# A change to a kernel

A Trainium2 kernel in Tile. Each change is traced through the code before it is run; then its result is given, and at the end why.

## The inputs

From the reference program:

~~~python
D_MODEL = 1024
BATCH = 1
SEQ = 512
DEPTH = 4
N_MIXERS = 3
N_HYENA = (DEPTH + 2) // 3
N_ATTN = (DEPTH + 1) // 3
N_POOL = DEPTH // 3
EPS = 1e-6
HY_ORDER = 2
HY_SHORT = 3
HY_EMB = 33
HY_BANDS = (HY_EMB - 1) // 2
HY_FW = 64
HY_INNER = 2
HY_TARGET = 1e-2
HY_FAST_PCT = 0.3
HY_SLOW_PCT = 1.5
HY_MIN_DECAY = math.log(HY_TARGET) / HY_SLOW_PCT
HY_MAX_DECAY = math.log(HY_TARGET) / HY_FAST_PCT
HEAD_DIM = 64
N_HEADS = D_MODEL // HEAD_DIM
N_KV = N_HEADS // 4
GROUP = N_HEADS // N_KV
WINDOW = 128
BLOCK = 128
REL_BUCKETS = 32
REL_MAX_DIST = 128
POOL_WINDOWS = (2, 4, 8, 16)
POOL_GROUP = D_MODEL // len(POOL_WINDOWS)
D_FF = -(-8 * D_MODEL // (3 * 256)) * 256
kernel_name = 'hybrid_hyena_swa_pool_encoder'
~~~

The reference program's inputs, by name, type and shape:

~~~text
x: float32 [1, 512, 1024]
norm_mix: float32 [4, 1024]
norm_ffn: float32 [4, 1024]
hy_w_in: float32 [2, 1024, 3072]
hy_b_in: float32 [2, 3072]
hy_conv_w: float32 [2, 3, 3072]
hy_conv_b: float32 [2, 3072]
hy_f_w1: float32 [2, 33, 64]
hy_f_b1: float32 [2, 64]
hy_f_wi: float32 [2, 2, 64, 64]
hy_f_bi: float32 [2, 2, 64]
hy_f_w3: float32 [2, 64, 4096]
hy_f_freq: float32 [2, 64]
hy_f_bias: float32 [2, 2, 1024]
hy_w_out: float32 [2, 1024, 1024]
hy_b_out: float32 [2, 1024]
at_w_qkv: float32 [1, 1024, 1536]
at_q_gain: float32 [1, 64]
at_k_gain: float32 [1, 64]
at_sink: float32 [1, 16]
at_w_o: float32 [1, 1024, 1024]
rel_table: float32 [32, 16]
pl_w: float32 [1, 4, 256, 256]
pl_b: float32 [1, 1024]
pl_scale: float32 [1, 1024]
ff_w_gate: float32 [4, 1024, 2816]
ff_w_up: float32 [4, 1024, 2816]
ff_w_down: float32 [4, 2816, 1024]
~~~

## The kernel

This version passes the check below. Parts that the changes do not touch are left out, as marked.

~~~python
import math
from contextlib import ExitStack
import numpy as np
import concourse.bass as bass
import concourse.tile as tile
from concourse import mybir
from concourse.masks import make_identity
F32 = mybir.dt.float32
F32R = mybir.dt.float32r
AF = mybir.ActivationFunctionType
ALU = mybir.AluOpType
AX = mybir.AxisListType
PSUM = bass.MemoryType.PSUM
DRAM = bass.MemoryType.DRAM
P = 128
D = 1024
KD = D // P
L = 512
R = 4
DEPTH = 4
FF = 2816
NF = FF // P
EPS = 1e-6
NB = L // P
NH = 16
HD = 64
NKV = 4
GS = 256
NG = D // GS
HY_EMB = 33
FW = 64
PW = P + 16
NEG = -1e30
WB = (2, 5)
UB = 8
WIDE = [[(1, 1)], [(1, 1)]]
FP = 6000
FA = 100
PI = math.pi
PI_DOWN = 3.1415925
MAGIC = 1.5 * 2.0 ** 23
TURN = (6.28125, 1.93500518798828125e-3, 3.0199159795074593e-07)
def pool_cols(n):
    return max(0, n * P - 8), min(L, n * P + P + 8)
def constants():
    f32 = np.float32
    c = {}
    f = np.arange(P)
    s = np.arange(P)
    fwd = np.zeros((P, 2, R, P))
    inv = np.zeros((P, R, 2, P))
    for r in range(R):
        n = ((2 * f[None, :] + 1) * (4 * s[:, None] + r)) % 2048
        a = n * (PI / 1024)
        fwd[:, 0, r] = np.cos(a)
        fwd[:, 1, r] = np.sin(a)
        inv[:, r, 0] = np.cos(a).T / 512
        inv[:, r, 1] = np.sin(a).T / 512
    c["dft_fwd"] = fwd.astype(f32)
    c["dft_inv"] = inv.astype(f32)
    c["dft_neg"] = np.stack([-fwd[:, 0, 2], -fwd[:, 1, 1], -fwd[:, 1, 2], -fwd[:, 0, 3]], 1).astype(f32)
    cc = np.arange(L)
    tpm = 4 * (cc % P) + cc // P
    bands = (HY_EMB - 1) // 2
    t = (np.arange(L, dtype=f32) / f32(L - 1)).astype(f32)
    ft = np.linspace(1e-4, bands - 1, bands).astype(f32)
    ang = (f32(2.0 * PI / L) * np.arange(L, dtype=f32))[:, None] * ft[None, :]
    z = np.concatenate([t[:, None], np.cos(ang), -np.sin(ang)], axis=1).astype(f32)
    c["zfeat"] = np.ascontiguousarray(z[tpm].T)
    d0, d1 = math.log(1e-2) / 1.5, math.log(1e-2) / 0.3
    deltas = np.abs(np.linspace(d0, d1, D).astype(f32))
    dec = np.exp((-t[:, None] * deltas[None, :]).astype(f32)).astype(f32)
    c["decay"] = np.ascontiguousarray(dec.reshape(P, R, D))
    rel = np.arange(4 * P) - (2 * P - 1)
    n = np.abs(rel)
    nf = np.maximum(n, 1).astype(f32)
    large = 8 + (np.log(nf / f32(8)) / f32(math.log(128 / 8)) * f32(8)).astype(np.int32)
    large = np.minimum(large, 15)
    buck = np.where(rel > 0, 16, 0) + np.where(n < 8, n, large)
    oh = np.zeros((33, 4 * P), f32)
    near = n <= P
    oh[buck[near], np.nonzero(near)[0]] = 1.0
    oh[32, ~near] = NEG
    c["bonehot"] = oh
    pb = np.zeros((P, 4, NB, PW))
    for g, w in enumerate((2, 4, 8, 16)):
        r = w // 2
        tt = np.arange(L)
        cnt = np.minimum(tt + r + 1, L) - np.maximum(tt - r, 0)
        m = (np.abs(tt[:, None] - tt[None, :]) <= r) / cnt[None, :] - np.eye(L)
        for n in range(NB):
            lo, hi = pool_cols(n)
            pb[:, g, n, :hi - lo] = m[n * P:(n + 1) * P, lo:hi]
    c["poolband"] = pb.astype(f32)
    return c
class Kernel:
    def __init__(self, ctx, tc, t, stages=None):
        self.ctx, self.tc, self.nc, self.t = ctx, tc, tc.nc, t
        self.n = 0
        self.stages = stages
        self.rn, self.kd, self.bias = {}, {}, {}
        self.pending = None
        self.hh, self.ready = {}, False
    def nm(self, s):
        self.n += 1
        return f"{s}_{self.n}"
    def tl(self, pool, shape, tag, dt=F32, bufs=None):
        kw = {} if bufs is None else {"bufs": bufs}
        return pool.tile(shape, dt, tag=tag, name=self.nm(tag), **kw)
    def setup(self):
        ctx, tc, nc = self.ctx, self.tc, self.nc
        self.per = per = ctx.enter_context(tc.tile_pool(name="per", bufs=1))
        self.wp = ctx.enter_context(tc.tile_pool(name="wp", bufs=2))
        self.wk = ctx.enter_context(tc.tile_pool(name="wk", bufs=2))
        self.mm = ctx.enter_context(tc.tile_pool(name="mm", bufs=4, space=PSUM))
        self.aux = ctx.enter_context(tc.tile_pool(name="aux", bufs=2, space=PSUM))
        self.dr = ctx.enter_context(tc.tile_pool(name="dr", bufs=1, space=DRAM))
        self.x = [self.tl(per, [P, L], f"x{k}") for k in range(KD)]
        self.ghs = self.tl(per, [P, KD, L], "ghs", F32R)
        self.gls = self.tl(per, [P, KD, L], "gls", F32R)
        self.gh = [self.ghs[:, k] for k in range(KD)]
        self.gl = [self.gls[:, k] for k in range(KD)]
        self.ident = self.tl(per, [P, P], "ident")
        with self.tc.high_priority(offset=10000):
            make_identity(nc, self.ident)
        self.ones = self.tl(per, [P, 1], "ones")
        nc.gpsimd.memset(self.ones, 1.0)
        self.mean1 = self.tl(per, [P, 1], "mean1")
        nc.gpsimd.memset(self.mean1, 1.0 / D)
    def load_x(self):
        nc, t = self.nc, self.t
        with self.tc.tile_pool(name="xin", bufs=1) as xp:
            with self.tc.high_priority(offset=20000):
                xs = [self.tl(xp, [P, R, L], f"xs{h}") for h in range(2)]
                for h in range(2):
                    nc.sync.dma_start(xs[h], t["x"][0].rearrange("(s r) d -> s r d", r=R)[:, :, h * L:(h + 1) * L])
                for k in range(KD):
                    ps = self.tl(self.mm, [P, L], "mm")
                    for r in range(R):
                        nc.tensor.transpose(ps[:, r * P:(r + 1) * P], xs[k // 4][:, r, k % 4 * P:(k % 4 + 1) * P],
                                            self.ident)
                    nc.scalar.copy(self.x[k], ps)
            self.load_vectors(xp)
    def load_vectors(self, xp):
        nc, t, per = self.nc, self.t, self.per
        def table(parts, name, eng=nc.sync):
            rows = sum(a.shape[0] for a in parts)
            stg = self.tl(xp, [P, P], f"s{name}")
            o = 0
            for a in parts:
                eng.dma_start(stg[o:o + a.shape[0]], a)
                o += a.shape[0]
            ps = self.tl(self.mm, [P, L], "mm")
            nc.tensor.transpose(ps[:, :rows], stg[:rows], self.ident[:rows, :rows])
            out = self.tl(per, [P, rows], name)
            nc.scalar.copy(out, ps[:, :rows])
            return out
        v = lambda a: a.rearrange("a (k p) -> (a k) p", p=P)
        with self.tc.high_priority(offset=15000):
# ... lines 160 to 162 left out
        self.g_mix = lambda i, k: va[:, 8 * i + k:8 * i + k + 1]
        self.g_ffn = lambda i, k: va[:, 32 + 8 * i + k:33 + 8 * i + k]
        self.pl_b = va[:, 64:72]
        self.pl_s = va[:, 72:80]
# ... lines 167 to 177 left out
        nc.scalar.mul(self.gq, self.gq, HD ** -0.5)
    def wload(self, w, k0, nk, c0, ncols):
        nc = self.nc
        with self.tc.high_priority(offset=10000):
            raw = self.tl(self.wp, [P, nk, ncols], "raw", bufs=WB[0])
            nc.sync.dma_start(raw, w[k0 * P:(k0 + nk) * P, c0:c0 + ncols].rearrange("(k p) c -> p k c", p=P))
            parts = []
            step = min(nk, 512 // ncols)
            for k in range(0, nk, step):
                hi = self.tl(self.wp, [P, step, ncols], "hi", F32R, bufs=WB[1])
                lo = self.tl(self.wp, [P, step, ncols], "lo", F32R, bufs=WB[1])
                nc.scalar.copy(hi, raw[:, k:k + step])
                nc.vector.tensor_tensor(lo, raw[:, k:k + step], hi.bitcast(F32), op=ALU.subtract)
                parts += [(hi[:, q], lo[:, q]) for q in range(step)]
        return parts
    def mm3(self, ps, ah, al, bh, bl, first, last):
        mm = self.nc.tensor.matmul
        mm(ps, ah, bh, start=first, stop=False)
        mm(ps, ah, bl, start=False, stop=False)
        mm(ps, al, bh, start=False, stop=last)
    def rstd_col(self, order, adder, room):
        nc = self.nc
        ssq = self.tl(self.wk, [P, L], "ssq", bufs=1)
        for k in range(KD):
            if k == 0:
                nc.scalar.activation(ssq, order(self.x[0]), AF.Square)
            else:
                sq = self.tl(self.wk, [P, L], "sq")
                nc.scalar.activation(sq, order(self.x[k]), AF.Square)
                adder.tensor_tensor(ssq, ssq, sq, op=ALU.add)
        ps = self.tl(room, [P, L], room.name)
        for r in range(R):
            nc.tensor.matmul(ps[:, r:r + 1], ssq[:, r * P:(r + 1) * P], self.mean1, start=True, stop=True)
        return self.rsqrt(ps[:, 0:R], [P, R], self.wk)
    def rsqrt(self, ps, shape, pool):
        nc = self.nc
        v, s, r, q = (self.tl(pool, shape, f"rs_{c}") for c in "vsrq")
        nc.vector.tensor_scalar(v, ps, EPS, None, op0=ALU.add)
        nc.scalar.activation(s, v, AF.Sqrt)
        nc.vector.reciprocal(r, s)
        nc.vector.tensor_tensor(q, r, r, op=ALU.mult)
        nc.vector.tensor_tensor(q, q, v, op=ALU.mult)
        nc.vector.tensor_scalar(q, q, -0.5, 1.5, op0=ALU.mult, op1=ALU.add)
        nc.vector.tensor_tensor(r, r, q, op=ALU.mult)
        return r
    @staticmethod
    def natural(a):
        return a.rearrange("p (r s) -> p s r", r=R)
    def rstd_row(self, adder):
        nc = self.nc
        rc = self.rstd_col(lambda a: a, adder, self.mm)
        ps = self.tl(self.mm, [P, L], "mm")
        for r in range(R):
            nc.tensor.matmul(ps[:, r * P:(r + 1) * P], rc[:, r:r + 1].broadcast_to([P, P]), self.ident,
                             start=True, stop=True)
        row = self.tl(self.wk, [P, L], "rstd", bufs=1)
        nc.scalar.copy(row, ps)
        return row
    def gx_split(self, g):
        nc = self.nc
        for k in range(KD):
            nc.scalar.activation(self.gh[k], self.x[k], AF.Copy, scale=g(k))
            nc.vector.scalar_tensor_tensor(self.gl[k], self.x[k], g(k), self.gh[k].bitcast(F32),
                                           op0=ALU.mult, op1=ALU.subtract)
    def ffn(self, i, last):
        nc, t = self.nc, self.t
        wg, wu, wd = t["ff_w_gate"][i], t["ff_w_up"][i], t["ff_w_down"][i]
        self.gx_split(lambda k: self.g_ffn(i, k))
        with self.tc.tile_pool(name=f"ffn{i}", bufs=2) as fp, self.tc.tile_pool(name=f"side{i}", bufs=1) as sp:
            side = self.early(sp)
            hh, hl = [], []
            for j in range(0, NF, 2):
                g = [self.tl(self.mm, [P, L], "mm") for _ in range(2)]
                u2 = self.tl(self.aux, [P, 2, L], "aux")
                u = [u2[:, 0], u2[:, 1]]
                for w, ps in ((wg, g), (wu, u)):
                    for k0 in (0, 4):
                        ws = self.wload(w, k0, 4, j * P, 2 * P)
                        for k in range(4):
                            for e in range(2):
                                c = slice(e * P, (e + 1) * P)
                                self.mm3(ps[e], ws[k][0][:, c], ws[k][1][:, c], self.gh[k0 + k], self.gl[k0 + k],
                                         k0 + k == 0, k0 + k == KD - 1)
                if j == 0:
                    rstd = self.rstd_row(nc.vector)
                else:
                    next(side, None)
                for e in range(2):
                    t1 = self.tl(fp, [P, L], "t1")
                    nc.vector.tensor_tensor(t1, g[e], rstd, op=ALU.mult)
                    nc.scalar.activation(t1, t1, AF.Silu)
                    t2 = self.tl(fp, [P, L], "t2")
                    nc.vector.tensor_tensor(t2, u[e], rstd, op=ALU.mult)
                    nc.vector.tensor_tensor(t2, t1, t2, op=ALU.mult)
                    a = self.tl(fp, [P, L], f"hh{j + e}", F32R, bufs=1)
                    b = self.tl(fp, [P, L], f"hl{j + e}", F32R, bufs=1)
                    nc.scalar.copy(a, t2)
                    nc.vector.tensor_tensor(b, t2, a.bitcast(F32), op=ALU.subtract)
                    hh.append(a)
                    hl.append(b)
            for half in range(2):
                if half == 0:
                    ps = [self.tl(self.mm, [P, L], "mm") for _ in range(4)]
                else:
                    p2 = [self.tl(self.aux, [P, 2, L], "aux") for _ in range(2)]
                    ps = [p2[0][:, 0], p2[0][:, 1], p2[1][:, 0], p2[1][:, 1]]
                for k0 in range(0, NF, 2):
                    ws = self.wload(wd, k0, 2, half * L, L)
                    for k in range(2):
                        for j in range(4):
                            c = slice(j * P, (j + 1) * P)
                            a, b = hh[k0 + k], hl[k0 + k]
                            st, sp = k0 + k == 0, k0 + k == NF - 1
                            if last:
                                self.mm3(ps[j], a[:, c], b[:, c], *ws[k], st, sp)
                            else:
                                self.mm3(ps[j], ws[k][0][:, c], ws[k][1][:, c], a, b, st, sp)
                if not last:
                    for j in range(4):
                        xk = self.x[4 * half + j]
                        nc.vector.tensor_tensor(xk, ps[j], xk, op=ALU.add)
                else:
                    self.store(fp, half, ps)
    def store(self, fp, half, ps):
        nc = self.nc
        ov = self.t["out"][0].rearrange("(s r) d -> s r d", r=R)
        for r in range(R):
            if half == 0:
                pt = self.tl(self.aux, [P, 2, L], "aux")[:, 0]
            else:
                pt = self.tl(self.mm, [P, L], "mm")
            for j in range(4):
# ... lines 310 to 315 left out
    def sine(self, fp, ps, b, fr, m):
        nc = self.nc
        a = self.tl(fp, [m, L], "sa")
        nc.vector.tensor_scalar(a, ps, b, fr, op0=ALU.add, op1=ALU.mult)
# ... lines 320 to 327 left out
        return h
    def filter_features(self, fp, hp, room, s):
        nc, t = self.nc, self.t
        zf = self.tl(fp, [HY_EMB, L], "zf")
# ... lines 332 to 354 left out
        lo = slice(FW, P)
# ... lines 356 to 360 left out
        c0 = o * D + q * GS
# ... lines 362 to 395 left out
    def filter_norm(self, fp, o, rn, ab, mx, fb):
        nc = self.nc
        n = GS // P
        pn = self.tl(self.aux, [P, 2, L], "aux")
        for k in range(n):
            nc.tensor.matmul(pn[:, 0, k:k + 1], mx[:, 0, k * P:(k + 1) * P], self.ones, start=True, stop=True)
        nc.vector.reciprocal(rn[:, o], pn[:, 0, 0:n])
        nc.tensor.matmul(pn[0:1, 1, :GS], self.ones, mx[:, 0], start=True, stop=True)
        t0 = self.tl(fp, [1, GS], "t0", bufs=1)
        nc.vector.tensor_tensor(t0, pn[0:1, 1, :GS], fb, op=ALU.mult)
        nc.vector.tensor_tensor(ab[0:1, 0, 0], ab[0:1, 0, 0], t0, op=ALU.add)
    def filter_spectrum(self, fp, s, o, q, ab, fwd, neg):
        nc = self.nc
        C, S = lambda r: fwd[:, 0, r], lambda r: fwd[:, 1, r]
# ... lines 410 to 413 left out
        for plan in (odd, even):
            ps = self.tl(self.aux, [P, 2, 2, GS], "aux")
            for ty in range(2):
                for e in range(2):
                    for m, (w, r) in enumerate(plan[ty][e]):
                        nc.tensor.matmul(ps[:, ty, e], w, ab[:, r, e], start=m == 0, stop=m == 1)
            parts.append(ps)
        ev = self.tl(fp, [P, 2, 2, GS], "k4", bufs=3)
        nc.scalar.copy(ev, parts[0])
        kd = self.dr.tile([P, 4, 2, GS], F32, tag=f"kd{s}{o}{q}", name=f"kd{s}{o}{q}")
        self.kd[s, o, q] = kd
        for h, op in ((0, ALU.add), (2, ALU.subtract)):
            kt = self.tl(fp, [P, 2, 2, GS], "k4", bufs=3)
            nc.vector.tensor_tensor(kt, parts[1], ev, op=op)
            nc.sync.dma_start(kd[:, h:h + 2], kt)
    def filters(self, s, fp, fwd, neg, ahead):
        nc, t = self.nc, self.t
        self.rn[s] = [self.tl(self.per, [P, 2, GS // P], f"rn{s}{q}") for q in range(NG)]
        units = [(o, q) for q in range(NG) for o in range(2)]
        dec = {}
        def times(o, q):
            if o == 0:
                dec[q] = self.tl(fp, [P, R, GS], "dec", bufs=1)
                nc.sync.dma_start(dec[q], t["decay"][:, :, q * GS:(q + 1) * GS])
            return self.filter_time(fp, s, o, q, self.hh[s], dec[q])
        with self.tc.high_priority(offset=ahead):
            nc.sync.dma_start(neg, t["dft_neg"])
            nc.sync.dma_start(fwd, t["dft_fwd"])
            made = times(*units[0])
        yield
        for n, (o, q) in enumerate(units):
            with self.tc.high_priority(offset=ahead):
                nxt = times(*units[n + 1]) if n + 1 < len(units) else None
                self.filter_norm(fp, o, self.rn[s][q], *made)
                self.filter_spectrum(fp, s, o, q, made[0], fwd, neg)
                made = nxt
            yield
    def hyena(self, s, i):
        nc, t = self.nc, self.t
        with self.tc.tile_pool(name=f"hy{s}", bufs=2) as hp, self.tc.tile_pool(name=f"hc{s}", bufs=1) as h1:
            self.fwd = self.tl(h1, [P, 2, R, P], "fwd")
            self.u = {}
            steps = None
            with ExitStack() as front:
                if s in self.rn:
                    nc.sync.dma_start(self.fwd, t["dft_fwd"])
                else:
                    fp = front.enter_context(self.tc.tile_pool(name=f"fil{s}", bufs=2))
                    f1 = front.enter_context(self.tc.tile_pool(name=f"mlp{s}", bufs=1))
                    with self.tc.high_priority(offset=FP + 10000):
                        for _ in self.filter_features(f1, fp, self.aux, s):
                            pass
                    neg = self.tl(fp, [P, 4, P], "neg", bufs=1)
                    steps = self.filters(s, fp, self.fwd, neg, FP)
                    next(steps)
                with self.tc.high_priority(offset=12000):
                    rstd = self.rstd_row(nc.vector)
                    for k in range(KD):
                        xn = self.tl(self.wk, [P, L], "sq")
                        nc.vector.scalar_tensor_tensor(xn, self.x[k], self.g_mix(i, k), rstd, op0=ALU.mult, op1=ALU.mult)
                        nc.scalar.copy(self.gh[k], xn)
                        nc.vector.tensor_tensor(self.gl[k], xn, self.gh[k].bitcast(F32), op=ALU.subtract)
                if steps:
                    for part, g in ((2, 0), (2, 1), (2, 2), (2, 3), (0, 0), (0, 1), (1, 0), (1, 1)):
                        self.u[part, g] = self.in_proj(hp, s, g, part)
                        next(steps)
            with self.tc.tile_pool(name=f"cv{s}", bufs=2) as cp, self.tc.tile_pool(name=f"z{s}", bufs=1) as zp:
                self.hyena_back(s, hp, cp, zp)
    def hyena_back(self, s, hp, cp, zp):
        nc, t, u = self.nc, self.t, self.u
        self.inv = self.tl(zp, [P, R, 2, P], "inv")
        nc.sync.dma_start(self.inv, t["dft_inv"])
        self.nf = self.tl(zp, [P, 2, 2, P], "nf")
        self.ni = self.tl(zp, [P, 4, P], "ni")
        nc.scalar.mul(self.nf, self.fwd[:, :, 2:4], -1.0)
        for j, (r, e) in enumerate(((1, 1), (2, 0), (2, 1), (3, 0))):
            nc.scalar.mul(self.ni[:, j], self.inv[:, r, e], -1.0)
        def project(part, half):
            for g in (2 * half, 2 * half + 1):
                if (part, g) not in u:
                    u[part, g] = self.in_proj(hp, s, g, part)
        def convolve(o, half):
            src, gate = ((2, 0), (0, 1))[o]
            with self.tc.high_priority(offset=5000):
                self.long_conv(cp, s, o, [(g, u[src, g], u[gate, g]) for g in (2 * half, 2 * half + 1)], (o, half) in WIDE[s])
        def back(half):
            zh = self.tl(zp, [P, 4, L], "zh", F32R)
            zl = self.tl(zp, [P, 4, L], "zl", F32R)
            with self.tc.high_priority(offset=5000):
                for g in range(2):
                    pt = self.tl(self.aux, [P, 2, L], "aux")
                    z = u[1, 2 * half + g]
                    for e in range(GS // P):
                        for r in range(R):
                            nc.tensor.transpose(pt[:, e, r * P:(r + 1) * P], z[:, r, e * P:(e + 1) * P], self.ident)
                    q = slice(2 * g, 2 * g + 2)
                    nc.scalar.copy(zh[:, q], pt)
                    nc.vector.tensor_tensor(zl[:, q], pt, zh[:, q].bitcast(F32), op=ALU.subtract)
            return zh, zl
        if u:
            self.flush()
            convolve(0, 0)
            project(0, 1)
            convolve(1, 0)
            z = back(0)
            self.flush()
            convolve(0, 1)
            project(1, 1)
            self.flush()
            self.out_proj(s, 0, *z)
            convolve(1, 1)
            self.out_proj(s, 1, *back(1))
        else:
            project(2, 0)
            project(0, 0)
            project(1, 0)
            convolve(0, 0)
            project(2, 1)
            convolve(1, 0)
            z = back(0)
            project(0, 1)
            self.flush()
            convolve(0, 1)
            project(1, 1)
            self.flush()
            self.out_proj(s, 0, *z)
            convolve(1, 1)
            self.out_proj(s, 1, *back(1))
    def in_proj(self, hp, s, g, part):
        nc, t = self.nc, self.t
        n = GS // P
        u = self.tl(hp, [P, R, GS], "u", bufs=UB)
        ps = [self.tl(self.mm, [P, L], "mm") for _ in range(n)]
        c0 = part * D + g * GS
        for k0 in (0, 4):
            ws = self.wload(t["hy_w_in"][s], k0, 4, c0, GS)
            for k in range(4):
                for e in range(n):
                    c = slice(e * P, (e + 1) * P)
                    self.mm3(ps[e], ws[k][0][:, c], ws[k][1][:, c], self.gh[k0 + k], self.gl[k0 + k],
                             k0 + k == 0, k0 + k == KD - 1)
        self.flush()
        j0 = c0 // P
        cw = self.hy_cw[s].rearrange("p (j c) -> p j c", j=3)[:, :, j0:j0 + n]
        cb = self.hy_cb(s, j0, j0 + n)
        if part < 2:
            rn = self.rn[s][g][:, part]
            cw0, cb0 = cw, cb
            cw = self.tl(hp, [P, 3, n], "cw")
            cb = self.tl(hp, [P, n], "cb")
            nc.vector.tensor_tensor(cw, cw0, rn.unsqueeze(1).broadcast_to([P, 3, n]), op=ALU.mult)
            nc.vector.tensor_tensor(cb, cb0, rn, op=ALU.mult)
        taps = []
        with self.tc.high_priority(offset=7000):
            for e in range(n):
                p = self.tl(hp, [P, L + 2 * P], "p")
                last = (R - 1) * P
                bias = self.hy_bi(s, j0 + e)
                nc.gpsimd.memset(p[:, 0:1], 0.0)
                nc.gpsimd.memset(p[:, L + 2 * P - 1:], 0.0)
                nc.scalar.activation(p[:, P:L + P], ps[e], AF.Identity, bias=bias)
                nc.scalar.activation(p[:, 1:P], ps[e][:, last:L - 1], AF.Identity, bias=bias)
                nc.scalar.activation(p[:, L + P:L + 2 * P - 1], ps[e][:, 1:P], AF.Identity, bias=bias)
                a = self.tl(hp, [P, L], "a")
                w = lambda q: cw[:, q, e:e + 1]
                nc.scalar.activation(a, p[:, P:L + P], AF.Identity, scale=w(1), bias=cb[:, e:e + 1])
                for q in (0, 2):
                    nc.vector.scalar_tensor_tensor(a, p[:, q * P:q * P + L], w(q), a, op0=ALU.mult, op1=ALU.add)
                taps.append(a)
        self.pending = u, taps
        return u
    def flush(self):
        if not self.pending:
            return
        u, taps = self.pending
        self.pending = None
        nc = self.nc
        with self.tc.high_priority(offset=7000):
            for e, a in enumerate(taps):
                pt = self.tl(self.mm, [P, R, P], "mm")
                for r in range(R):
                    nc.tensor.transpose(pt[:, r], a[:, r * P:(r + 1) * P], self.ident)
                nc.scalar.copy(u[:, :, e * P:(e + 1) * P], pt)
    def long_conv(self, hp, s, o, jobs, wide):
        nc = self.nc
        mm, tt = nc.tensor.matmul, nc.vector.tensor_tensor
        fwd, inv, nf, ni = self.fwd, self.inv, self.nf, self.ni
        chains = []
        for g, u, gate in jobs:
# ... lines 603 to 606 left out
            U = self.tl(hp, [P, 4, 2, GS], "c8")
# ... lines 608 to 633 left out
        for kt, a, b, U, gate in chains:
# ... lines 635 to 660 left out
            tt(gate, y, gate, op=ALU.mult)
    def out_proj(self, s, half, zh, zl):
        nc = self.nc
        for h in range(2):
# ... lines 665 to 677 left out
    def attention(self, i):
        nc, t = self.nc, self.t
        with self.tc.tile_pool(name="att1", bufs=1) as a1:
            self.v = self.tl(a1, [P, NB, NKV * HD], "v")
            self.qT = [self.tl(a1, [P, L], f"qT{j}") for j in range(NH // 2)]
            self.kT = [self.tl(a1, [P, L], f"kT{g}") for g in range(NKV)]
            fwd = self.tl(a1, [P, 2, R, P], "fwd")
            neg = self.tl(a1, [P, 4, P], "neg")
            units = [(g, n, e) for g in range(NKV) for n in range(NB) for e in range(2)]
            made, put = {}, {}
            with ExitStack() as inner:
                ap = inner.enter_context(self.tc.tile_pool(name="att", bufs=2))
                with self.tc.tile_pool(name="qkv", bufs=2) as qp, self.tc.tile_pool(name="mlp1", bufs=1) as m1:
                    for _ in self.early(m1):
                        pass
                    self.bias[0] = [self.load_bias(ap, 0, e) for e in range(2)]
                    for _ in self.qkv(i, qp, a1):
                        for j in range(2):
                            made[j] = self.scores(ap, *units[j])
                fp = inner.enter_context(self.tc.tile_pool(name="fil1", bufs=2))
                steps = self.filters(1, fp, fwd, neg, FA)
                next(steps)
                for j in range(len(units) + 3):
                    if 2 <= j < len(units):
                        made[j] = self.scores(ap, *units[j])
                    if 0 <= j - 2 < len(units):
                        put[j - 2] = self.mix_values(ap, *units[j - 2], *made.pop(j - 2))
                    if 0 <= j - 3:
                        self.put_values(*units[j - 3], put.pop(j - 3))
                    if 0 <= j - 1 < len(units):
                        made[j - 1] = self.turn(ap, *made[j - 1])
                    if j % 4 == 1:
                        next(steps, None)
            self.project(t["at_w_o"][0], self.natural)
    def qkv(self, i, ap, a1):
# ... lines 713 to 721 left out
        for cg in (2, 0, 1):
# ... lines 723 to 763 left out
            for j in range(4):
# ... lines 765 to 769 left out
                else:
                    nc.scalar.activation(kT[j], pt, AF.Copy, scale=self.gk)
    def early(self, pool):
        if not self.ready:
            self.ready = True
            yield from self.bias_rows(pool)
            yield from self.filter_features(pool, self.per, self.mm, 1)
    def bias_rows(self, pool):
# ... lines 778 to 783 left out
        ps = self.tl(self.mm, [P, L], "mm")
# ... lines 785 to 788 left out
        self.rows = self.dr.tile([NH, P, L], F32, tag="rows", name="rows")
# ... lines 790 to 792 left out
    def load_bias(self, ap, g, e):
        bias = self.tl(ap, [P, 2, 3 * P], "bias", bufs=3)
        h0 = 4 * g + 2 * e
        self.nc.gpsimd.dma_start(bias, bass.AP(self.rows.tensor, self.rows.offset + h0 * P * L + P - 1,
                                               [[L - 1, P], [P * L, 2], [1, 3 * P]]))
        return bias
    def scores(self, ap, g, n, e):
# ... lines 800 to 809 left out
        for j in range(2):
# ... lines 811 to 815 left out
            nc.vector.tensor_tensor_reduce(sj[:, :w], ps[:, :w], bias[:, j, b0:b0 + w],
                                           1.0, self.sink[:, h0 + j:h0 + j + 1], ALU.add, ALU.max, m[:, j:j + 1])
            s.append(sj)
        es = self.tl(ap, [P, 2], "es", bufs=4)
        nc.vector.tensor_tensor(es, self.sink[:, h0:h0 + 2], m[:, 0:2], op=ALU.subtract)
        nc.vector.tensor_scalar(m[:, 2:4], m[:, 0:2], -1.0, None, op0=ALU.mult)
        den = self.tl(ap, [P, 2], "den", bufs=4)
        for j in range(2):
            nc.scalar.activation(s[j][:, :w], s[j][:, :w], AF.Exp, bias=m[:, 2 + j:3 + j], accum_out=den[:, j:j + 1])
        nc.scalar.activation(es, es, AF.Exp)
        nc.vector.tensor_tensor(den, den, es, op=ALU.add)
        nc.vector.reciprocal(den, den)
        return kb, s, den
    def turn(self, ap, kb, s, den):
        nc = self.nc
        w = len(kb) * P
        pts, prs = [], []
        for j in range(2):
            pt = self.tl(self.mm, [P, L], "mm")
            for b in range(len(kb)):
                nc.tensor.transpose(pt[:, b * P:(b + 1) * P], s[j][:, b * P:(b + 1) * P], self.ident)
            pr = self.tl(ap, [P, 3 * P], "pr", bufs=4)
            if j:
                nc.scalar.copy(pr[:, :w], pt[:, :w])
            else:
                nc.vector.tensor_copy(pr[:, :w], pt[:, :w])
            pts.append(pt)
            prs.append(pr)
        return kb, pts, prs, den
    def mix_values(self, ap, g, n, e, kb, pts, prs, den):
        nc = self.nc
        o = self.tl(ap, [P, 2, HD], "o", bufs=3)
        for j in range(2):
            out = pts[j][:, 3 * P:3 * P + HD]
            for b, k in enumerate(kb):
                nc.tensor.matmul(out, prs[j][:, b * P:(b + 1) * P], self.v[:, k, g * HD:(g + 1) * HD],
                                 start=b == 0, stop=b == len(kb) - 1)
            nc.scalar.activation(o[:, j], out, AF.Copy, scale=den[:, j:j + 1])
        return o
    def put_values(self, g, n, e, o):
        nc = self.nc
        pt = self.tl(self.mm, [P, L], "mm")
        nc.tensor.transpose(pt[:, :P], o.rearrange("p j d -> p (j d)"), self.ident)
        hi = self.gh[2 * g + e][:, n * P:(n + 1) * P]
        nc.scalar.copy(hi, pt[:, :P])
        nc.vector.tensor_tensor(self.gl[2 * g + e][:, n * P:(n + 1) * P], pt[:, :P], hi.bitcast(F32), op=ALU.subtract)
    def project(self, w, order):
        nc = self.nc
        for j in range(0, KD, 2):
            ps = [self.tl(self.mm, [P, L], "mm") for _ in range(2)]
            for k0 in (0, 4):
                ws = self.wload(w, k0, 4, j * P, 2 * P)
                for k in range(4):
                    for e in range(2):
                        c = slice(e * P, (e + 1) * P)
                        self.mm3(ps[e], ws[k][0][:, c], ws[k][1][:, c], self.gh[k0 + k], self.gl[k0 + k],
                                 k0 + k == 0, k0 + k == KD - 1)
            for e in range(2):
                xk = order(self.x[j + e])
                nc.vector.tensor_tensor(xk, ps[e].rearrange("p (s r) -> p s r", r=R), xk, op=ALU.add)
    def pool(self):
        nc, t = self.nc, self.t
        with self.tc.tile_pool(name="pool", bufs=2) as pp:
            band = self.tl(pp, [P, 4, NB, PW], "band", bufs=1)
            nc.sync.dma_start(band, t["poolband"])
            nat = []
            for k in range(KD):
                xk = self.tl(pp, [P, L], f"nat{k}", bufs=1)
                nc.scalar.copy(xk, self.natural(self.x[k]))
                nat.append(xk)
            xt = []
            for n in range(NB):
                ps = self.tl(self.aux, [P, D], "aux")
                for k in range(KD):
                    nc.tensor.transpose(ps[:, k * P:(k + 1) * P], nat[k][:, n * P:(n + 1) * P], self.ident)
                sq = self.tl(pp, [P, D], "sq")
                ss = self.tl(pp, [P, 1], "ss")
                nc.scalar.activation(sq, ps, AF.Square, scale=1.0 / 32, accum_out=ss)
                rs = self.rsqrt(ss, [P, 1], pp)
                xn = self.tl(pp, [P, D], f"xn{n}", bufs=1)
                nc.vector.tensor_scalar(xn, ps, rs, None, op0=ALU.mult)
                xt.append(xn)
            bs = self.tl(pp, [P, KD], "bs", bufs=1)
            nc.vector.tensor_tensor(bs, self.pl_b, self.pl_s, op=ALU.mult)
            for k in range(KD):
                ps = self.tl(self.mm, [P, L], "mm")
                segs = []
                for n in range(NB):
                    lo, hi = pool_cols(n)
                    cuts = sorted({lo, max(lo, n * P + 8 * (n > 0)), min(hi, n * P + P - 8 * (n < NB - 1)), hi})
                    segs += [(c0, c1, n) for c0, c1 in zip(cuts, cuts[1:])]
                segs.sort()
                for q, (c0, c1, n) in enumerate(segs):
                    lo = pool_cols(n)[0]
                    nc.tensor.matmul(ps[:, c0:c1], xt[n][:, k * P:(k + 1) * P], band[:, k // 2, n, c0 - lo:c1 - lo],
                                     start=q == 0, stop=q == len(segs) - 1)
                d = self.tl(pp, [P, L], "d")
                nc.vector.tensor_scalar(self.natural(d), ps.rearrange("p (s r) -> p s r", r=R), self.g_mix(2, k), None,
                                        op0=ALU.mult)
                nc.scalar.copy(self.gh[k], d)
                nc.vector.tensor_tensor(self.gl[k], d, self.gh[k].bitcast(F32), op=ALU.subtract)
            for g in range(4):
                ws = self.wload(t["pl_w"][0, g], 0, 2, 0, 2 * P)
                for e in range(2):
                    j = 2 * g + e
                    c = slice(e * P, (e + 1) * P)
                    ps = self.tl(self.mm, [P, L], "mm")
                    for k in range(2):
                        self.mm3(ps, ws[k][0][:, c], ws[k][1][:, c], self.gh[2 * g + k], self.gl[2 * g + k], k == 0, k == 1)
                    y = self.tl(pp, [P, L], "y")
                    nc.scalar.activation(y, ps, AF.Identity, scale=self.pl_s[:, j:j + 1], bias=bs[:, j:j + 1])
                    nc.vector.tensor_tensor(self.x[j], self.x[j], y, op=ALU.add)
    def build(self):
        self.setup()
        self.load_x()
        for s in self.stages or [("mix", 0), ("ffn", 0), ("mix", 1), ("ffn", 1), ("mix", 2), ("ffn", 2), ("mix", 3), ("ffn", 3)]:
            if s[0] == "ffn":
                self.ffn(s[1], s[1] == DEPTH - 1)
            elif s[1] % 3 == 0:
                self.hyena(s[1] // 3, s[1])
            elif s[1] % 3 == 1:
                self.attention(s[1])
            else:
                self.pool()
_INS = ['x', 'norm_mix', 'norm_ffn', 'hy_w_in', 'hy_b_in', 'hy_conv_w', 'hy_conv_b', 'hy_f_w1', 'hy_f_b1',
        'hy_f_wi', 'hy_f_bi', 'hy_f_w3', 'hy_f_freq', 'hy_f_bias', 'hy_w_out', 'hy_b_out',
        'at_w_qkv', 'at_q_gain', 'at_k_gain', 'at_sink', 'at_w_o', 'rel_table',
        'pl_w', 'pl_b', 'pl_scale', 'ff_w_gate', 'ff_w_up', 'ff_w_down']
def kernel(**inputs):
    import concourse.bacc as _bacc
    from concourse.bass_utils import run_bass_kernel_spmd as _run
    nc = _bacc.Bacc("TRN2", target_bir_lowering=False, num_devices=1)
    arrays, t = {}, {}
    given = {name: np.ascontiguousarray(inputs[name]) for name in _INS}
    given.update(constants())
    for name, a in given.items():
        arrays[f"in_{name}"] = a
        t[name] = nc.dram_tensor(f"in_{name}", a.shape, F32, kind="ExternalInput").ap()
    t["out"] = nc.dram_tensor("out", (1, L, D), F32, kind="ExternalOutput").ap()
    with tile.TileContext(nc) as tc, ExitStack() as ctx:
        Kernel(ctx, tc, t).build()
    r = _run(nc, [arrays], core_ids=[0])
    return r.results[0]["out"]
~~~

## The check

Each version is built for the chip and then run in the instruction-level simulator with its race detector on. The run must end, and the outputs must be finite and agree with the reference within bounds. A version can fail by a data race, a semaphore race, a deadlock, NaN or inf, wrong values, a read of memory that it has not written, or a refusal by the build. The simulator fills memory that was never written with NaN and refuses most reads of bytes that still belong to an earlier tile. Tile gives a tile its slot at its first write; tiles of one tag take their slots in the order in which the code first writes them, while other ready work may be reordered; a deadlock over slots is found when the kernel is built.

## Change 1, to the kernel above

~~~diff
--- before.py
+++ after.py
@@ -29,19 +29,18 @@
 NG = D // GS
 HY_EMB = 33
 FW = 64
-PW = P + 16
 NEG = -1e30
 WB = (2, 5)
 UB = 8
 WIDE = [[(1, 1)], [(1, 1)]]
 FP = 6000
+AHEAD = 3000
+FRONT = [[(2, 0)], [(2, 1)], [], [(0, 0)], [(0, 1)], [(1, 0)], [], [(1, 1)]]
 FA = 100
 PI = math.pi
 PI_DOWN = 3.1415925
 MAGIC = 1.5 * 2.0 ** 23
 TURN = (6.28125, 1.93500518798828125e-3, 3.0199159795074593e-07)
-def pool_cols(n):
-    return max(0, n * P - 8), min(L, n * P + P + 8)
 def constants():
     f32 = np.float32
     c = {}
@@ -82,16 +81,18 @@
     oh[buck[near], np.nonzero(near)[0]] = 1.0
     oh[32, ~near] = NEG
     c["bonehot"] = oh
-    pb = np.zeros((P, 4, NB, PW))
+    pb, pe = np.zeros((P, 4, NB, P)), np.zeros((P, 4, 16))
     for g, w in enumerate((2, 4, 8, 16)):
         r = w // 2
         tt = np.arange(L)
         cnt = np.minimum(tt + r + 1, L) - np.maximum(tt - r, 0)
         m = (np.abs(tt[:, None] - tt[None, :]) <= r) / cnt[None, :] - np.eye(L)
         for n in range(NB):
-            lo, hi = pool_cols(n)
-            pb[:, g, n, :hi - lo] = m[n * P:(n + 1) * P, lo:hi]
+            pb[:, g, n] = m[n * P:(n + 1) * P, n * P:(n + 1) * P]
+        pe[:, g, :8] = m[0:P, P:P + 8]
+        pe[:, g, 8:] = m[P:2 * P, P - 8:P]
     c["poolband"] = pb.astype(f32)
+    c["pooledge"] = pe.astype(f32)
     return c
 class Kernel:
     def __init__(self, ctx, tc, t, stages=None):
@@ -244,7 +245,7 @@
         wg, wu, wd = t["ff_w_gate"][i], t["ff_w_up"][i], t["ff_w_down"][i]
         self.gx_split(lambda k: self.g_ffn(i, k))
         with self.tc.tile_pool(name=f"ffn{i}", bufs=2) as fp, self.tc.tile_pool(name=f"side{i}", bufs=1) as sp:
-            side = self.early(sp)
+            side = self.early(sp) if i == 0 else iter(())
             hh, hl = [], []
             for j in range(0, NF, 2):
                 g = [self.tl(self.mm, [P, L], "mm") for _ in range(2)]
@@ -474,8 +475,9 @@
                         nc.scalar.copy(self.gh[k], xn)
                         nc.vector.tensor_tensor(self.gl[k], xn, self.gh[k].bitcast(F32), op=ALU.subtract)
                 if steps:
-                    for part, g in ((2, 0), (2, 1), (2, 2), (2, 3), (0, 0), (0, 1), (1, 0), (1, 1)):
-                        self.u[part, g] = self.in_proj(hp, s, g, part)
+                    for some in FRONT:
+                        for part, g in some:
+                            self.u[part, g] = self.in_proj(hp, s, g, part)
                         next(steps)
             with self.tc.tile_pool(name=f"cv{s}", bufs=2) as cp, self.tc.tile_pool(name=f"z{s}", bufs=1) as zp:
                 self.hyena_back(s, hp, cp, zp)
@@ -513,10 +515,12 @@
         if u:
             self.flush()
             convolve(0, 0)
+            project(1, 0)
+            project(2, 1)
             project(0, 1)
+            self.flush()
             convolve(1, 0)
             z = back(0)
-            self.flush()
             convolve(0, 1)
             project(1, 1)
             self.flush()
@@ -873,47 +877,66 @@
             for e in range(2):
                 xk = order(self.x[j + e])
                 nc.vector.tensor_tensor(xk, ps[e].rearrange("p (s r) -> p s r", r=R), xk, op=ALU.add)
-    def pool(self):
-        nc, t = self.nc, self.t
-        with self.tc.tile_pool(name="pool", bufs=2) as pp:
-            band = self.tl(pp, [P, 4, NB, PW], "band", bufs=1)
+    def pool_turn(self, pool, half):
+        nc = self.nc
+        nat = []
+        for k in range(4 * half, 4 * half + 4):
+            xk = self.tl(pool, [P, L], f"nat{k}")
+            nc.scalar.copy(xk, self.natural(self.x[k]))
+            nat.append(xk)
+        out = []
+        for n in range(NB):
+            ps = self.tl(self.mm, [P, L], "mm")
+            for k in range(4):
+                nc.tensor.transpose(ps[:, k * P:(k + 1) * P], nat[k][:, n * P:(n + 1) * P], self.ident)
+            xt = self.tl(pool, [P, L], f"xt{half}{n}")
+            nc.vector.tensor_copy(xt, ps)
+            sq = self.tl(self.wk, [P, L], "sq")
+            nc.scalar.activation(sq, ps, AF.Square, scale=1.0 / 32, accum_out=self.pool_ss[:, half, n:n + 1])
+            out.append(xt)
+        return out
+    def pool(self, ahead):
+        nc, t = self.nc, self.t
+        self.pool_ss = self.tl(ahead, [P, 2, NB], "ss")
+        bs = self.tl(ahead, [P, KD], "bs")
+        nc.vector.tensor_tensor(bs, self.pl_b, self.pl_s, op=ALU.mult)
+        with self.tc.high_priority(offset=AHEAD):
+            xt = [self.pool_turn(ahead, 0)]
+        with self.tc.tile_pool(name="pool", bufs=2) as pp, self.tc.tile_pool(name="pool1", bufs=1) as p1:
+            band = self.tl(p1, [P, 4, NB, P], "band")
+            edge = self.tl(p1, [P, 4, 16], "edge")
+            near = [self.tl(p1, [P, 4, P], f"near{n}") for n in range(NB)]
+            far = [self.tl(p1, [P, 2, 4, P], f"far{n}") for n in range(NB)]
             nc.sync.dma_start(band, t["poolband"])
-            nat = []
-            for k in range(KD):
-                xk = self.tl(pp, [P, L], f"nat{k}", bufs=1)
-                nc.scalar.copy(xk, self.natural(self.x[k]))
-                nat.append(xk)
-            xt = []
+            nc.sync.dma_start(edge, t["pooledge"])
             for n in range(NB):
-                ps = self.tl(self.aux, [P, D], "aux")
-                for k in range(KD):
-                    nc.tensor.transpose(ps[:, k * P:(k + 1) * P], nat[k][:, n * P:(n + 1) * P], self.ident)
-                sq = self.tl(pp, [P, D], "sq")
-                ss = self.tl(pp, [P, 1], "ss")
-                nc.scalar.activation(sq, ps, AF.Square, scale=1.0 / 32, accum_out=ss)
-                rs = self.rsqrt(ss, [P, 1], pp)
-                xn = self.tl(pp, [P, D], f"xn{n}", bufs=1)
-                nc.vector.tensor_scalar(xn, ps, rs, None, op0=ALU.mult)
-                xt.append(xn)
-            bs = self.tl(pp, [P, KD], "bs", bufs=1)
-            nc.vector.tensor_tensor(bs, self.pl_b, self.pl_s, op=ALU.mult)
+                nc.gpsimd.memset(far[n], 0.0)
+            xt.append(self.pool_turn(p1, 1))
+            ss = self.tl(p1, [P, NB], "st")
+            nc.vector.tensor_tensor(ss, self.pool_ss[:, 0], self.pool_ss[:, 1], op=ALU.add)
+            rs = self.rsqrt(ss, [P, NB], p1)
+            for n in range(NB):
+                f = rs[:, n:n + 1]
+                nc.vector.tensor_scalar(near[n], band[:, :, n], f, None, op0=ALU.mult)
+                nc.vector.tensor_scalar(far[n][96:P, 0, :, 0:8], edge[96:P, :, 0:8], f[96:P], None, op0=ALU.mult)
+                nc.vector.tensor_scalar(far[n][0:32, 1, :, P - 8:], edge[0:32, :, 8:], f[0:32], None, op0=ALU.mult)
             for k in range(KD):
                 ps = self.tl(self.mm, [P, L], "mm")
-                segs = []
+                c, g = slice(k % 4 * P, (k % 4 + 1) * P), k // 2
+                x = xt[k // 4]
                 for n in range(NB):
-                    lo, hi = pool_cols(n)
-                    cuts = sorted({lo, max(lo, n * P + 8 * (n > 0)), min(hi, n * P + P - 8 * (n < NB - 1)), hi})
-                    segs += [(c0, c1, n) for c0, c1 in zip(cuts, cuts[1:])]
-                segs.sort()
-                for q, (c0, c1, n) in enumerate(segs):
-                    lo = pool_cols(n)[0]
-                    nc.tensor.matmul(ps[:, c0:c1], xt[n][:, k * P:(k + 1) * P], band[:, k // 2, n, c0 - lo:c1 - lo],
-                                     start=q == 0, stop=q == len(segs) - 1)
-                d = self.tl(pp, [P, L], "d")
-                nc.vector.tensor_scalar(self.natural(d), ps.rearrange("p (s r) -> p s r", r=R), self.g_mix(2, k), None,
-                                        op0=ALU.mult)
-                nc.scalar.copy(self.gh[k], d)
-                nc.vector.tensor_tensor(self.gl[k], d, self.gh[k].bitcast(F32), op=ALU.subtract)
+                    terms = [(x[n][:, c], near[n][:, g])]
+                    if n:
+                        terms.append((x[n - 1][:, c], far[n - 1][:, 0, g]))
+                    if n < NB - 1:
+                        terms.append((x[n + 1][:, c], far[n + 1][:, 1, g]))
+                    for q, (w, v) in enumerate(terms):
+                        nc.tensor.matmul(ps[:, n * P:(n + 1) * P], w, v, start=q == 0, stop=q == len(terms) - 1)
+                src = ps.rearrange("p (s r) -> p s r", r=R)
+                gain = self.g_mix(2, k)
+                nc.scalar.activation(self.natural(self.gh[k]), src, AF.Copy, scale=gain)
+                nc.vector.scalar_tensor_tensor(self.natural(self.gl[k]), src, gain, self.natural(self.gh[k].bitcast(F32)),
+                                               op0=ALU.mult, op1=ALU.subtract)
             for g in range(4):
                 ws = self.wload(t["pl_w"][0, g], 0, 2, 0, 2 * P)
                 for e in range(2):
@@ -928,15 +951,20 @@
     def build(self):
         self.setup()
         self.load_x()
-        for s in self.stages or [("mix", 0), ("ffn", 0), ("mix", 1), ("ffn", 1), ("mix", 2), ("ffn", 2), ("mix", 3), ("ffn", 3)]:
-            if s[0] == "ffn":
-                self.ffn(s[1], s[1] == DEPTH - 1)
-            elif s[1] % 3 == 0:
-                self.hyena(s[1] // 3, s[1])
-            elif s[1] % 3 == 1:
-                self.attention(s[1])
-            else:
-                self.pool()
+        todo = self.stages or [(kind, i) for i in range(DEPTH) for kind in ("mix", "ffn")]
+        with ExitStack() as ahead:
+            for n, (kind, i) in enumerate(todo):
+                if kind == "ffn":
+                    if todo[n + 1:n + 2] == [("mix", 2)]:
+                        self.ahead = ahead.enter_context(self.tc.tile_pool(name="ahead", bufs=1))
+                    self.ffn(i, i == DEPTH - 1)
+                elif i % 3 == 0:
+                    self.hyena(i // 3, i)
+                elif i % 3 == 1:
+                    self.attention(i)
+                else:
+                    self.pool(self.ahead)
+                    ahead.close()
 _INS = ['x', 'norm_mix', 'norm_ffn', 'hy_w_in', 'hy_b_in', 'hy_conv_w', 'hy_conv_b', 'hy_f_w1', 'hy_f_b1',
         'hy_f_wi', 'hy_f_bi', 'hy_f_w3', 'hy_f_freq', 'hy_f_bias', 'hy_w_out', 'hy_b_out',
         'at_w_qkv', 'at_q_gain', 'at_k_gain', 'at_sink', 'at_w_o', 'rel_table',
~~~

### Trace

1. Hunks in order.
- `PW` and `pool_cols` go; `AHEAD` and `FRONT` come in.
- `poolband` becomes [P,4,NB,P] diagonal blocks; new DRAM input `pooledge` [P,4,16].
- `ffn`: `early` runs only for i == 0.
- `hyena`: the front loop follows `FRONT`; tag "u" (UB = 8 slots), generator `steps`.
- `hyena_back`, `if u:` branch: `project(1,0)` and `project(2,1)` added, one `flush` moved.
- `pool_turn` is new: tags nat, xt, "mm" PSUM tiles, "sq", `pool_ss`.
- `pool` rewritten: band, edge, near, far, st, per-block matmul groups, direct gh/gl writes.
- `build`: pool "ahead" opened before ffn 1, closed after `pool`.

2. `early`: stage order is mix0, ffn0, mix1. ffn0 sets `ready` at its first `next(side, None)`, so later generators were already empty. `iter(())` behaves the same.

3. `steps` yields once plus once per unit: 1 + 8 = 9. One `next` precedes the loop and `FRONT` has 8 entries, so 9 calls match. Does `rn` exist before `in_proj` reads it? Loop step t writes unit t-1; units are (0,0),(1,0),(0,1),(1,1),... as (o,q). Entry 4, (0,0), needs `rn[0][:,0]`, from step 1. Entry 5, (0,1), needs (0,1), step 3. Entry 6, (1,0), needs step 2. Entry 8, (1,1), needs (1,1), step 4. All precede their readers.

4. Flushes. `in_proj` flushes the previous pending job, and the first `self.flush()` in `hyena_back` writes (1,1). `convolve(0,0)` reads u[2,0], u[2,1], u[0,0], u[0,1], all flushed. `project(1,0)` finds both present. `project(2,1)` makes (2,2),(2,3); `project(0,1)` makes (0,2),(0,3); the flush writes (0,3) before `convolve(0,1)`.

5. Slots of "u": front takes 6, (2,2),(2,3) take 7 and 8. (0,2) and (0,3) need u[2,0], u[2,1], whose last reader `convolve(0,0)` is earlier in the code. (1,2) is first written inside `in_proj(1,3)`, after `convolve(1,0)` and `back(0)` freed u[0,0..1] and u[1,0..1]. No cycle over slots; the body of `long_conv` is left out.

6. Pool nesting: "ahead" opens before ffn1's pools and closes after "pool" and "pool1" have closed, so the order is last in, first out. `ExitStack.close()` followed by the `with` exit leaves nothing to close twice.

7. Space during ffn1, per partition: per is x 16 + ghs 16 + gls 16 KiB plus about 5 KiB of small tiles; wp is raw 2×4 + hi 5×2 + lo 5×2 = 28 KiB; wk is ssq 2 + sq 4 + rstd 2 = 8 KiB; ffn is t1, t2 8 + hh/hl 44×2 = 96 KiB; ahead adds nat0..3 8 + xt00..03 8 = 16 KiB and small tiles. The sum is about 201 KiB against about 208 usable. Left-out tiles in `per` (among them `filter_features(pool, self.per, ...)`) cannot be added, so the total cannot be formed exactly. ffn0 carries the side pool instead of ahead. This stays a moderate risk of refusal.

8. `pool_turn`, n = 0: `ps` is [P, 512] fp32, one 2 KiB bank. Four transposes fill it. Then `nc.vector.tensor_copy(xt, ps)` reads it on VectorE and `nc.scalar.activation(sq, ps, AF.Square, ...)` reads it on ScalarE. The two have no data dependency. Is this a collision? The Trainium skill, PSUM — Partial Sum Buffer, states that two engines on one bank and quadrant collide, reads against reads included. Tile's bank tracker serializes any same-bank pair of two engines within one tensor, and both reads are of the tile `ps`, so they are ordered. The old code had an explicit chain through `rs`; the new one rests on the tracker.

9. `pool_ss[:, half, n:n+1]`: eight accumulator writes cover [P,2,4]. The add reads them after both `pool_turn` calls. Scale 1/32 squared is 1/1024, and the halves sum to the mean over D. Partition is the token of block n, matching `rs[:, n]`. `rsqrt` in p1 allocates each of its four tags once, so bufs=1 suffices.

10. Early half: `pool_turn(ahead, 0)` reads x0..x3, which ffn1 updates after half 0 of its down projection; the code order gives the read-after-write. Half 1 of ffn1 holds the aux tiles, so the "mm" slots are free once those adds finish. "sq" in wk was last used by `rstd_row`, earlier in the code.

11. `far[n]` is memset whole on GpSimd, then written on [96:128] and [0:32]. In0 `edge[96:P]` and pointer `f[96:P]` start on the same partition as the output, a quadrant start; likewise at 0. Half-width 8 puts nonzero rows at 120..127 of `m[0:P, P:P+8]` and rows 0..7 of `m[P:2P, P-8:P]`, both inside the copied ranges. `cnt` at columns 120..135 is the full window, equal to that at the boundaries 256 and 384, so one `pe` serves every boundary.

12. Matmul groups, k = 0. n = 0: terms x[0]·near[0] (start), x[1]·far[1][:,1] into columns 0..127, nonzero in the last 8. n = 1: own block, x[0]·far[0][:,0] (first 8 columns), x[2]·far[2][:,1]. n = 3: own block and x[2]·far[2][:,0]. Each `start` clears the written bits of the whole bank, but the earlier group is complete by then and data stays; matmuls complete in program order. Every term is 128 wide, so accumulation meets set bits. `rs` scales the contraction row's token: far[n-1] pairs with x[n-1], far[n+1] with x[n+1], correctly. For k = 5, `x = xt[1]`, c = 128..255, g = 2: channel block 5, window 8.

13. Evacuation: `self.natural(self.gh[k])` is viewed p s r, as is `src`, the same mapping the old `natural(d)` had. ScalarE writes gain·src rounded to float32r; VectorE computes src·gain − gh with one PSUM tensor input, an SBUF pointer scalar and one SBUF tensor. This is the form of `gx_split` with a PSUM source. The read of gh orders VectorE after ScalarE on that bank. A strided float32r output is new; the Trainium skill does not say it is refused.

14. The `pl_w` loop updates x[j] after the nat copies, which precede it in code; `bs` lives in ahead, still open there.

15. Weighing. No certain fault appears on the printed lines. Possible ones: SBUF space in ffn1 with 16 KiB more (refusal), then the unchained VectorE and ScalarE reads of `ps` in `pool_turn`. That pair is the riskiest new access, closed by both lines naming the one tile `ps`, which Tile serializes by bank. The version is expected to pass.

Verdict before the run: it passes the check (chance of passing: 66 in 100).

### Result

The version passed the check.

## Why change 1 passed

A near version failed with a data race:

~~~text
PsumBankConflict: PSUM bank conflict (core 0): PE WRITE(mm_2417_11271) and the earlier PE WRITE(mm_2417_11271) both use PSUM bank 1, partitions 0-31, and nothing orders them: the earlier instruction is PE instruction #5706 and engine PE is only synchronized with PE instructions through #5703. PSUM collision: two Tensor Engine matmuls from different row tiles (stationary operands at SBUF partitions 0 and 96, tiling mode 32x128) write the same PSUM bank quadrant (partitions 0-127 and 0-127) without ordering. The PE array runs different row tiles of one tiling mode concurrently; on trn2 this is NRT error 1004 (PSUM_COLLISION) at 4 or more fp32 columns per matmul and silently wrong sums at 1-2 c [cut]
~~~

From that version to this one:

~~~diff
--- before.py
+++ after.py
@@ -907,5 +907,5 @@
             edge = self.tl(p1, [P, 4, 16], "edge")
             near = [self.tl(p1, [P, 4, P], f"near{n}") for n in range(NB)]
-            far = [self.tl(p1, [P, 4, P], f"far{n}") for n in range(NB)]
+            far = [self.tl(p1, [P, 2, 4, P], f"far{n}") for n in range(NB)]
             nc.sync.dma_start(band, t["poolband"])
             nc.sync.dma_start(edge, t["pooledge"])
@@ -919,6 +919,6 @@
                 f = rs[:, n:n + 1]
                 nc.vector.tensor_scalar(near[n], band[:, :, n], f, None, op0=ALU.mult)
-                nc.vector.tensor_scalar(far[n][96:P, :, 0:8], edge[96:P, :, 0:8], f[96:P], None, op0=ALU.mult)
-                nc.vector.tensor_scalar(far[n][0:32, :, P - 8:], edge[0:32, :, 8:], f[0:32], None, op0=ALU.mult)
+                nc.vector.tensor_scalar(far[n][96:P, 0, :, 0:8], edge[96:P, :, 0:8], f[96:P], None, op0=ALU.mult)
+                nc.vector.tensor_scalar(far[n][0:32, 1, :, P - 8:], edge[0:32, :, 8:], f[0:32], None, op0=ALU.mult)
             for k in range(KD):
                 ps = self.tl(self.mm, [P, L], "mm")
@@ -928,7 +928,7 @@
                     terms = [(x[n][:, c], near[n][:, g])]
                     if n:
-                        terms.append((x[n - 1][96:P, c], far[n - 1][96:P, g]))
+                        terms.append((x[n - 1][:, c], far[n - 1][:, 0, g]))
                     if n < NB - 1:
-                        terms.append((x[n + 1][0:32, c], far[n + 1][0:32, g]))
+                        terms.append((x[n + 1][:, c], far[n + 1][:, 1, g]))
                     for q, (w, v) in enumerate(terms):
                         nc.tensor.matmul(ps[:, n * P:(n + 1) * P], w, v, start=q == 0, stop=q == len(terms) - 1)
~~~

The most fragile place is the group of up to three matmuls that accumulate into `ps[:, n * P:(n + 1) * P]` of one "mm" bank. In the near version the edge terms were `x[n - 1][96:P, c]` and `x[n + 1][0:32, c]`. For n = 1 and n = 2 these are two consecutive 32-row matmuls, with stationary operands at partitions 96 and 0, writing partitions 0-127 of the same bank. The message names the same kind of pair, first met between the `x[n + 1][0:32, c]` of n = 0 and the `x[n - 1][96:P, c]` of n = 1: "different row tiles (stationary operands at SBUF partitions 0 and 96, tiling mode 32x128)".

The rule comes from the message and from the Trainium skill, PSUM — Partial Sum Buffer: different row tiles cannot access one bank at the same time, and software must synchronize them. Queue order on TensorE does not do so.

This version passes full operands, `x[n - 1][:, c]` with `far[n - 1][:, 0, g]` and `x[n + 1][:, c]` with `far[n + 1][:, 1, g]`, so all terms start at partition 0 and span 128 rows, and no row tiles exist. The new axis of size 2 in `far` keeps the two edge blocks apart, so neither leaks into the other term. `nc.gpsimd.memset(far[n], 0.0)` makes the remaining rows contribute zero.

On a chip. No chip run of this version is shown, and a pass in the simulator leaves that open.

The trace in hindsight. The forecast was right. Steps 11 and 12 decided it: the memset with the edge writes, and full operands in every term. Step 12 never raised row tiles, and step 15 named the two reads of `ps` as riskiest; those passed the race detector. Step 3 says "(1,1), needs (1,1), step 4": `in_proj(g=1, part=1)` reads `rn[1][:, 1]`, unit (1,1) at index 3, written at step 4, which holds. The pass settles the doubts on SBUF space (step 7) and the strided float32r output (step 13) for the build and simulator. Steps 5 and 7 rested partly on left-out lines.

To carry over. When matmuls of one tiling mode accumulating into one PSUM bank and quadrant take operands sliced to 32 partitions, compare their start partitions: different starts are different row tiles and collide without a wait or an explicit drain. Full 128-row operands with zeroed rows avoid it, provided each term has its own zero-padded block.
